# A change to a kernel

A Trainium2 kernel in Tile. Each change is traced through the code before it is run; then its result is given, and at the end why.

## The inputs

From the reference program:

~~~python
D_MODEL = 1024
BATCH = 1
SEQ = 512
DEPTH = 2
N_EVEN = (DEPTH + 1) // 2
N_ODD = DEPTH // 2
NORM_EPS = 1e-6
S5_WIDTH = D_MODEL // 2
S5_GROUP = 16
S5_GROUPS = S5_WIDTH // S5_GROUP
S5_STATE = 64
S5_DT_MIN = 1e-3
S5_DT_MAX = 1e-1
HG_WIDTH = D_MODEL // 2
HG_HEADS = 4
HG_KDIM = HG_WIDTH // HG_HEADS
HG_VDIM = HG_WIDTH // HG_HEADS
HG_CHUNK = 64
IN0_COLS = S5_WIDTH + 2 * HG_HEADS * HG_KDIM + 2 * HG_WIDTH
ATT_HEAD_DIM = 64
ATT_HEADS_PER_GROUP = 8
ATT_BRANCHES = ((128, 1), (512, 4), (2048, 16))
N_BRANCH = len(ATT_BRANCHES)
ATT_BLOCK = 128
ATT_GROUP_WIDTH = ATT_HEADS_PER_GROUP * ATT_HEAD_DIM
IN1_COLS = 3 * N_BRANCH * ATT_GROUP_WIDTH
ROT_DIM = ATT_HEAD_DIM // 4
ROPE_THETA = 500000.0
D_FF = 2816
CONV_W = 3
kernel_name = "hybrid_s5_hgrn2_dilated_convffn"
~~~

The reference program's inputs, by name, type and shape:

~~~text
x: float32 [1, 512, 1024]
positions: int32 [1, 512]
norm_mix: float32 [2, 1024]
norm_ffn: float32 [2, 1024]
norm_final: float32 [1024]
mix_w_in: float32 [1, 1024, 2560]
mix_w_out: float32 [1, 1024, 1024]
s5_A_re: float32 [1, 32, 64]
s5_A_im: float32 [1, 32, 64]
s5_log_dt: float32 [1, 32]
s5_B_re: float32 [1, 32, 64, 16]
s5_B_im: float32 [1, 32, 64, 16]
s5_C_re: float32 [1, 32, 16, 64]
s5_C_im: float32 [1, 32, 16, 64]
s5_D: float32 [1, 32, 16]
s5_glu_w: float32 [1, 512, 512]
s5_glu_b: float32 [1, 512]
hgrn_gamma: float32 [2, 512]
hgrn_norm: float32 [1, 512]
att_w_qkv: float32 [1, 1024, 4608]
att_w_o: float32 [1, 512, 1024]
ffn_w_in: float32 [2, 1024, 5632]
ffn_conv_w: float32 [2, 3, 5632]
ffn_conv_b: float32 [2, 5632]
ffn_w_out: float32 [2, 2816, 1024]
~~~

## The kernel

This version passes the check below. Parts that the changes do not touch are left out, as marked.

~~~python
import math
from contextlib import ExitStack
import numpy as np
import concourse.bass as bass
import concourse.tile as tile
from concourse import mybir
F32 = mybir.dt.float32
F32R = mybir.dt.float32r
I32 = mybir.dt.int32
AF = mybir.ActivationFunctionType
OP = mybir.AluOpType
D = 1024
T = 512
KD = 8
FF = 2816
NF = FF // 128
EPS = 1e-6
PI = math.pi
INV2PI = 1.0 / (2.0 * PI)
MAGIC = 12582912.0
C1 = 6.28125
C2 = 2.0 * PI - C1
TURN_HI = float(np.float32(INV2PI))
TURN_LO = INV2PI - TURN_HI
TWOPI = 6.283185
NEG = -1e30
BF = mybir.dt.bfloat16
LN2A = 0.693359375
LN2B = math.log(2.0) - LN2A
def _const():
# ... lines 31 to 40 left out
    for l in range(5):
        B = 1 << l
# ... lines 43 to 57 left out
MASK, COFF, CONST = _const()
NC1 = COFF["ident"][1]
class Weights:
    def __init__(self, k, ap, unit, first=0):
        self.k, self.ap, self.unit = k, ap, unit
        self.n = ap.shape[1] // unit
        self.per = max(1, 2048 // unit)
        self.at = 0
        self.stage, self.left, self.i = None, 0, 0
        self.first = first
    def load(self):
        k, u = self.k, self.unit
        n = 1 if self.at < self.first else min(self.per, self.n - self.at)
        self.stage, self.left, self.i = k.wst.tile([128, 2048], F32, name="stg"), n, 0
        k.nc.sync.dma_start(self.stage[:, :n * u], self.ap[:, self.at * u:(self.at + n) * u])
    def next(self):
        k, nc, u = self.k, self.k.nc, self.unit
        if self.left == 0:
            self.load()
        s = self.stage[:, self.i * u:(self.i + 1) * u]
        self.i, self.left = self.i + 1, self.left - 1
        hi = k.wsp.tile([128, 1024], F32R, name="whi")
        lo = k.wsp.tile([128, 1024], F32R, name="wlo")
        nc.scalar.activation(hi[:, :u], s, AF.Copy)
        nc.vector.tensor_tensor(lo[:, :u], s, hi[:, :u].bitcast(F32), op=OP.subtract)
        self.at += 1
        return hi, lo
class Chains:
    def __init__(self):
        self.live = []
    def add(self, chain):
        self.live.append(chain)
    def step(self):
        for c in list(self.live):
            if next(c, self) is self:
                self.live.remove(c)
    def drain(self):
        while self.live:
            self.step()
class Kernel:
    def __init__(self, tc, a, out, dbg=None, stop=None):
        self.tc, self.nc, self.a, self.out = tc, tc.nc, a, out
        self.dbg = dbg or (lambda *x: None)
        self.stop = stop
    def run(self):
        tc, nc = self.tc, self.nc
        with ExitStack() as ctx:
            P = lambda name, bufs=1, **kw: ctx.enter_context(tc.tile_pool(name=name, bufs=bufs, **kw))
# ... lines 106 to 111 left out
            self.cst = self.cp.tile([128, CONST.shape[1]], F32, name="cst")
            for name, (u, v) in COFF.items():
                setattr(self, name, self.cst[:, u:v])
            self.gn = self.cp.tile([128, 5, KD], F32, name="gn")
            nc.sync.dma_start(self.gn, self.a["gn"])
            self.s5a = self.cp.tile([128, 3, 32], F32, name="s5a")
            nc.scalar.dma_start(self.s5a, self.a["s5a"])
            nc.scalar.dma_start(self.cst[:, :NC1], self.a["cst"][:, :NC1])
            self.ones = self.cp.tile([128, 128], F32, name="ones")
# ... lines 121 to 128 left out
            self.final()
    def mm3(self, pt, sh, sl, mh, ml, first, last):
        mm = self.nc.tensor.matmul
        mm(pt, sh, mh, start=first, stop=False)
        mm(pt, sl, mh, start=False, stop=False)
        mm(pt, sh, ml, start=False, stop=last)
    def split(self, hi, lo, x, hi_out=None, lo_out=None):
        nc = self.nc
        nc.scalar.activation(hi, x, AF.Copy)
        nc.vector.tensor_tensor(lo, x, hi.bitcast(F32), op=OP.subtract)
    def accbank(self):
        return self.acc.tile([128, T], F32, name="pt")
    def auxbank(self):
        return self.aux.tile([128, T], F32, name="px")
    def rsqrt(self, y, x, pool, n):
        V = self.nc.vector
        t = pool.tile([128, n], F32, name="rqt")
        i = pool.tile([128, n], I32, name="rqi")
        V.tensor_scalar(i, x.bitcast(I32), -0.5, 1597463007.0, op0=OP.mult, op1=OP.add)
        g = i.bitcast(F32)
        for s in range(3):
            V.scalar_tensor_tensor(t, g, -0.5, g, op0=OP.mult, op1=OP.mult)
            V.tensor_tensor(t, t, x, op=OP.mult)
            V.scalar_tensor_tensor(y, t, 1.5, g, op0=OP.add, op1=OP.mult)
            g = y
    def norm(self, gi, split=True):
        self.ngi, self.nsplit = gi, split
        if split:
            self.xh = self.xp.tile([128, KD, T], F32R, name="xh")
            self.xl = self.xp.tile([128, KD, T], F32R, name="xl")
        else:
            self.hg = self.xp.tile([128, KD, T], F32, name="xh")
        self.ss = [self.xp.tile([128, T], F32, name=f"ss{i}") for i in range(2)]
    def norm_add(self, i, x, first=False):
# ... lines 163 to 168 left out
        sq = ss if i < 2 else self.xp.tile([128, T], F32, name=f"sq{i % 2}")
# ... lines 170 to 177 left out
    def rms_cols(self, classes=False):
        nc, ss = self.nc, self.ss
        n = 8 if classes else 4
        pn = self.auxbank()
        for b in range(n):
            for i in range(2):
                x = ss[i][:, 128 * b:128 * b + 128] if b < 4 else ss[i].rearrange("p (i r) -> p r i", r=4)[:, b - 4]
                nc.tensor.matmul(pn[:, b:b + 1], x, self.meanw, start=(i == 0), stop=(i == 1))
        rc = self.xp.tile([128, 8], F32, name="rc")
        ms = self.xp.tile([128, 8], F32, name="ms")
        nc.vector.tensor_scalar(ms[:, :n], pn[:, :n], EPS, None, op0=OP.add)
        self.rsqrt(rc[:, :n], ms[:, :n], self.xp, n)
        return rc
    def rms_rows(self, rc, copy=True):
        nc = self.nc
        pb = self.auxbank()
        for b in range(4):
            nc.tensor.transpose(pb[:, 128 * b:128 * b + 128], rc[:, b:b + 1].to_broadcast([128, 128]), self.ident)
        if not copy:
            return pb
        rs = self.xp.tile([128, T], F32, name="rs")
        nc.scalar.activation(rs, pb, AF.Copy)
        return rs
    def proj(self, w):
        xh, xl = self.xh, self.xl
        hi, lo = w.next()
        pt = self.accbank()
        for q in range(KD):
            b = slice(128 * q, 128 * q + 128)
            self.mm3(pt, hi[:, b], lo[:, b], xh[:, q], xl[:, q], q == 0, q == KD - 1)
        return pt
    def turns(self, r, x, tmp):
        V = self.nc.vector
        V.tensor_scalar(tmp, x, INV2PI, MAGIC, op0=OP.mult, op1=OP.add)
        V.tensor_scalar(tmp, tmp, -MAGIC, None, op0=OP.add)
        V.scalar_tensor_tensor(r, tmp, -C1, x, op0=OP.mult, op1=OP.add)
        V.scalar_tensor_tensor(r, tmp, -C2, r, op0=OP.mult, op1=OP.add)
        V.tensor_scalar(tmp, r, TURN_HI, None, op0=OP.mult)
        V.scalar_tensor_tensor(r, r, TURN_LO, tmp, op0=OP.mult, op1=OP.add)
        V.tensor_scalar(r, r, 0.5, -0.5, op0=OP.min, op1=OP.max)
    def frac(self, eng, x, tmp):
        eng.tensor_scalar(tmp, x, MAGIC, -MAGIC, op0=OP.add, op1=OP.add)
        eng.tensor_tensor(x, x, tmp, op=OP.subtract)
    def sincos(self, s, c, r, scale=TWOPI):
        A = self.nc.scalar
        A.activation(s, r, AF.Sin, scale=scale)
        A.activation(c, r, AF.Sin, scale=0.5 * TWOPI)
        A.activation(c, c, AF.Square)
        A.activation(c, c, AF.Copy, scale=-2.0, bias=1.0)
    def exp(self, out, x, pool, n):
        V = self.nc.vector
        t = lambda name, d=F32: pool.tile([128, n], d, name=name)
# ... lines 230 to 238 left out
        V.tensor_scalar(k, k, 127.0, 0.0, op0=OP.add, op1=OP.max)
        V.tensor_scalar(e, k, 8388608.0, None, op0=OP.mult)
        V.scalar_tensor_tensor(out, p, 1.0, e.bitcast(F32), op0=OP.add, op1=OP.mult)
    def layer0(self):
        tc, nc, a = self.tc, self.nc, self.a
        with ExitStack() as ctx:
            P = lambda name, bufs=1, **kw: ctx.enter_context(tc.tile_pool(name=name, bufs=bufs, **kw))
# ... lines 246 to 248 left out
            x = self.big.tile([128, KD, T], F32, name="H")
# ... lines 250 to 270 left out
            self.u = self.w1.tile([128, 4, T], F32, name="u")
            self.gate = [self.w1.tile([128, T], F32, name=f"gg{h}") for h in range(4)]
            self.v = self.w1.tile([128, 4, T], F32, name="v")
            ch = Chains()
            def gate(h):
                gg = self.gate[h]
                nc.vector.tensor_tensor(gg, self.proj(w), rs, op=OP.mult)
                nc.scalar.activation(gg, gg, AF.Silu)
            with tc.tile_pool(name="s50", bufs=2) as self.s5p, tc.tile_pool(name="s51", bufs=1) as self.s51:
# ... lines 280 to 297 left out
            with tc.tile_pool(name="mo", bufs=1) as mo:
                self.mh = mo.tile([128, KD, T], F32R, name="mh")
                self.ml = mo.tile([128, KD, T], F32R, name="ml")
                with tc.tile_pool(name="hg0", bufs=2) as self.hgp, tc.tile_pool(name="hg1", bufs=1) as self.hg1:
# ... lines 302 to 310 left out
                    self.h = h = self.big.tile([128, KD, T], F32, name="H")
# ... lines 312 to 318 left out
    def tmp(self):
        return self.wk.tile([128, T], F32, name="b", bufs=self.nb)
    def hgrn_small(self):
        nc, w1 = self.nc, self.hg1
        V = nc.vector
        t = lambda name, *s: w1.tile([128, *s], F32, name=name)
# ... lines 325 to 341 left out
        nc, xh, xl, rc = self.nc, self.xh, self.xl, self.rc
        pv = [self.accbank() for _ in range(4)]
# ... lines 344 to 355 left out
    def hgrn_head(self, h, pf, pq, rs):
        nc, wk = self.nc, self.hgp
        V, PL, mm = nc.vector, nc.gpsimd, nc.tensor.matmul
        t = lambda name, *s: wk.tile([128, *s], F32, name=name)
        f, k, q, Q, F = (t(n, T) for n in ("hf", "hk", "hq", "hQ", "hF"))
        V.tensor_tensor(f, pf, rs, op=OP.mult)
# ... lines 362 to 364 left out
        V.tensor_tensor(q, pq, rs, op=OP.mult)
        nc.scalar.activation(q, q, AF.Silu)
        V.tensor_tensor(Q, q, f, op=OP.mult)
# ... lines 368 to 381 left out
        for l in range(9):
            B = 1 << l
# ... lines 384 to 443 left out
        pt = self.auxbank()
# ... lines 445 to 447 left out
        gg = self.gate[h]
        V.scalar_tensor_tensor(gg, pt, self.hng[:, h:h + 1], gg, op0=OP.mult, op1=OP.mult)
        self.split(self.mh[:, 4 + h], self.ml[:, 4 + h], gg)
    def hgrn_inner(self, h, s1, m):
        nc = self.nc
        V = nc.vector
        V.tensor_tensor(m, s1, self.hmask[:, None, :].to_broadcast([128, 4, 112]), op=OP.mult)
        for l in range(5):
            B = 1 << l
            d = m[:, :, 80:112].rearrange("p c (n two b) -> p c n two b", two=2, b=B)[:, :, :, 1]
            V.tensor_tensor(d, d, m[:, :, 16 * l:16 * l + 16].rearrange("p c (n b) -> p c n b", b=B), op=OP.add)
        for s in range(4):
            r = slice(32 * s, 32 * s + 32)
            nc.gpsimd.tensor_copy(self.attd[h % 2][r, :, r], m[r, :, 80:112])
    def glu(self):
        nc = self.nc
        z = self.big.tile([128, KD, T], F32R, name="H")
        for i in range(4):
            self.split(z[:, i], z[:, 4 + i], self.u[:, i])
        gb = self.w1.tile([128, 4], F32, name="glub")
        nc.scalar.dma_start(gb, self.a["glub"])
        w = Weights(self, self.a["w_glu"], 512)
        for m in range(4):
            hi, lo = w.next()
            pt = self.accbank()
            for q in range(4):
                b = slice(128 * q, 128 * q + 128)
                self.mm3(pt, hi[:, b], lo[:, b], z[:, q], z[:, 4 + q], q == 0, q == 3)
            sg = self.tmp()
            nc.scalar.activation(sg, pt, AF.Sigmoid, bias=gb[:, m:m + 1])
            nc.vector.tensor_tensor(sg, sg, self.u[:, m], op=OP.mult)
            im = sg.rearrange("p (i m) -> p m i", i=8)
            nat = lambda x: x[:, m].rearrange("p (m i) -> p m i", i=8)
            self.split(nat(self.mh), nat(self.ml), im)
            yield
    def mix_out(self, w, k0, first):
        nc = self.nc
        for m in range(KD):
            hi, lo = w.next()
            pt = self.accbank()
            for q in range(4):
                b = slice(128 * q, 128 * q + 128)
                self.mm3(pt, hi[:, b], lo[:, b], self.mh[:, k0 + q], self.ml[:, k0 + q], q == 0, q == 3)
            if first:
                xr = self.tmp()
                nc.scalar.dma_start(xr, self.a["xT"][:, m])
                nc.vector.tensor_tensor(self.h[:, m], xr, pt, op=OP.add)
            else:
                nc.vector.tensor_tensor(self.h[:, m], self.h[:, m], pt, op=OP.add)
            yield m
    def s5_small(self):
        nc, a, w1 = self.nc, self.a, self.s51
        G = 32
        sp = self.s5a
        z = lambda name, *s: [w1.tile([128, *s], F32, name=f"{name}{i}") for i in range(2)]
        self.bb = w1.tile([128, 8, 48], F32, name="bb")
        self.ca, self.tz = z("ca", 8, 10, 16), z("tz", 8, 128)
        nc.gpsimd.memset(self.bb, 0.0)
        for i in range(2):
            nc.gpsimd.memset(self.ca[i][:, :, 0], 0.0)
            nc.gpsimd.memset(self.tz[i], 0.0)
        self.s5D = w1.tile([128, 4], F32, name="s5D")
        nc.scalar.dma_start(self.s5D, a["s5D"])
        are, aim, ldt = sp[:, 0], sp[:, 1], sp[:, 2]
        t = lambda name, *s: w1.tile([128, *s], F32, name=name)
        dt, la, ph, tmp = t("dt", G), t("la", G), t("ph", G), t("tmp", G)
        V = nc.vector
        self.exp(dt, ldt, w1, G)
        V.tensor_tensor(la, are, dt, op=OP.mult)
        V.tensor_tensor(ph, aim, dt, op=OP.mult)
        self.turns(ph, ph, tmp)
        jv = self.jv[:, None, :].to_broadcast([128, G, 9])
        ang, tm9, mag, sn, cs = (t(n, G, 9) for n in ("ang", "tm9", "mag", "sn", "cs"))
        V.tensor_tensor(ang, ph[:, :, None].to_broadcast([128, G, 9]), jv, op=OP.mult)
        self.frac(V, ang, tm9)
        V.memset(mag[:, :, 0:1], 1.0)
# ... lines 524 to 528 left out
        V.tensor_tensor(cs, cs, mag, op=OP.mult)
        V.tensor_tensor(sn, sn, mag, op=OP.mult)
# ... lines 531 to 533 left out
        V.tensor_tensor(den, are, are, op=OP.mult)
        V.tensor_tensor(t1, aim, aim, op=OP.mult)
        V.tensor_tensor(den, den, t1, op=OP.add)
# ... lines 537 to 539 left out
        V.tensor_tensor(cre, nr, are, op=OP.mult)
        V.tensor_tensor(t1, ni, aim, op=OP.mult)
        V.tensor_tensor(cre, cre, t1, op=OP.add)
        V.tensor_tensor(cre, cre, den, op=OP.mult)
        V.tensor_tensor(cim, ni, are, op=OP.mult)
        V.tensor_tensor(t1, nr, aim, op=OP.mult)
        V.tensor_tensor(cim, cim, t1, op=OP.subtract)
        V.tensor_tensor(cim, cim, den, op=OP.mult)
        self.cre = cre
        self.cims = t("cims", G)
        V.tensor_scalar(self.cims, cim, self.sgn, None, op0=OP.mult)
# ... lines 551 to 554 left out
        V.tensor_scalar(self.pims, sn, self.sgn, None, op0=OP.mult)
    def s5_in(self, ft, pt, rs):
        nc = self.nc
        ui = self.u[:, ft].rearrange("p (j m) -> p m j", j=8)
        nc.vector.tensor_tensor(ui, pt.rearrange("p (m j) -> p m j", j=8),
                                rs.rearrange("p (m j) -> p m j", j=8), op=OP.mult)
        d = self.dr.tile([8, 128, 64], F32, name="ud")
        nc.scalar.dma_start(d.rearrange("j p m -> p j m"), self.u[:, ft].rearrange("p (j m) -> p j m", j=8))
        U = self.s51.tile([128, 8, 64], F32, name=f"U{ft}")
        nc.scalar.dma_start(U, d.rearrange("j (c g) m -> (j c) g m", g=8))
        self.U.append(U)
    def s5_setup(self, ft):
        nc, a, wk, w1 = self.nc, self.a, self.s5p, self.s51
        gs = slice(8 * ft, 8 * ft + 8)
        V, PL = nc.vector, nc.gpsimd
        t = lambda name, *s, p=wk: p.tile([128, *s], F32, name=name)
        B = lambda ap, s: ap.to_broadcast([128, *s])
        raw = t("raw", 4, 8, 16, p=w1)
        nc.scalar.dma_start(raw, a["s5b"][:, ft])
        b1, b2, c1, c2 = (raw[:, i] for i in range(4))
        bb = self.bb
        bs, tb = t("bs", 8, 16, p=w1), t("tb", 8, 16, p=w1)
        bbm = bb[:, :, 16:32]
        cre = B(self.cre[:, gs, None], (8, 16))
        cim = B(self.cims[:, gs, None], (8, 16))
        V.tensor_tensor(bbm, b1, cre, op=OP.mult)
        V.tensor_tensor(tb, b2, cim, op=OP.mult)
        V.tensor_tensor(bbm, bbm, tb, op=OP.add)
        V.tensor_tensor(bs, b2, cre, op=OP.mult)
        V.tensor_tensor(tb, b1, cim, op=OP.mult)
        V.tensor_tensor(bs, bs, tb, op=OP.subtract)
        g1, g2 = t("g1", 8, 8, 16, p=w1), t("g2", 8, 8, 16, p=w1)
        dims = (8, 8, 16)
        PL.tensor_tensor(g1, B(bbm[:, :, None, :], dims), B(self.pre[:, gs, 7::-1][:, :, :, None], dims), op=OP.mult)
        PL.tensor_tensor(g2, B(bs[:, :, None, :], dims), B(self.pims[:, gs, 7::-1][:, :, :, None], dims), op=OP.mult)
        V.tensor_tensor(g1, g1, g2, op=OP.add)
        gt = t("gt", 8, 192)
        for h in range(2):
            px = self.auxbank()
            for q in range(4):
                nc.tensor.transpose(px[:, 128 * q:128 * q + 128], g1[:, 4 * h + q].rearrange("p j c -> p (j c)"), self.ident)
            pv = px.rearrange("p (q n) -> p q n", q=4)
            nc.scalar.activation(gt[:, 4 * h:4 * h + 4, 0:128], pv, AF.Copy)
            nc.scalar.activation(gt[:, 4 * h:4 * h + 4, 128:192], pv[:, :, 0:64], AF.Copy)
        ca, c_t = self.ca[ft % 2], w1.tile([128, 8, 9, 16], F32, name="g2")
        dims = (8, 9, 16)
        cam = ca[:, :, 1:10]
        PL.tensor_tensor(cam, B(c1[:, :, None, :], dims), B(self.pres[:, gs][:, :, :, None], dims), op=OP.mult)
        PL.tensor_tensor(c_t, B(c2[:, :, None, :], dims), B(self.pim[:, gs][:, :, :, None], dims), op=OP.mult)
        V.tensor_tensor(cam, cam, c_t, op=OP.subtract)
        tz = self.tz[ft % 2]
        for h in range(2):
            px = self.auxbank()
            pv = px.rearrange("p (q n) -> p q n", q=4)
            for q in range(4):
                for r in range(4):
                    g, n = 4 * h + q, 128 - 32 * r
                    for e in range(2):
                        nc.tensor.matmul(pv[32 * r:32 * r + 32, q, 0:n], bb[:, g, 16 - 16 * e:48 - 16 * e],
                                         ca[:, g, 1 - e:9 - e - 2 * r].rearrange("p d c -> p (d c)"),
                                         start=(e == 0), stop=(e == 1))
            for r in range(4):
                o = slice(32 * r, 32 * r + 32)
                nc.scalar.activation(tz[o, 4 * h:4 * h + 4, 32 * r:128], pv[o, :, 0:128 - 32 * r], AF.Copy)
        ang, tmp = (self.tmp().rearrange("p (g m) -> p g m", g=8) for _ in range(2))
        cs, sn, dec = (t(n, 8, 64) for n in ("cs64", "sn64", "dec"))
        PL.tensor_tensor(ang, B(self.psi[:, gs, None], (8, 64)), B(self.mv[:, None, :], (8, 64)), op=OP.mult)
        self.frac(PL, ang, tmp)
        self.sincos(sn, cs, ang, self.sgnt)
        PL.tensor_copy(dec, B(self.mag8[:, gs, None], (8, 64)))
        PL.memset(dec[:, :, 0:1], 0.0)
        return gt, ca, tz, cs, sn, dec
    def s5_chain(self, i, tables):
        if i:
            yield
        yield from self.s5_data(i, tables)
        yield
        tables = self.s5_setup(i + 2)
        yield
        yield from self.s5_data(i + 2, tables)
    def s5_data(self, ft, tables):
        nc = self.nc
        V, PL = nc.vector, nc.gpsimd
        gt, ca, tz, cs, sn, dec = tables
        U = self.U[ft]
        pa, pb = self.auxbank(), self.auxbank()
        for g in range(8):
            o = slice(64 * g, 64 * g + 64)
            nc.tensor.matmul(pa[:, o], gt[:, g, 0:128], U[:, g], start=True, stop=True)
            nc.tensor.matmul(pb[:, o], gt[:, g, 64:192], U[:, g], start=True, stop=True)
        f = lambda ap: ap.rearrange("p g m -> p (g m)")
        z, t2, zs = self.tmp(), self.tmp(), self.tmp()
        V.tensor_tensor(z, pa, f(cs), op=OP.mult)
        V.tensor_tensor(t2, pb, f(sn), op=OP.mult)
        V.tensor_tensor(z, z, t2, op=OP.add)
        V.tensor_tensor_scan(zs, f(dec), z, 0.0, op0=OP.mult, op1=OP.add)
        yield
        pz = self.auxbank()
        nc.tensor.matmul(pz, self.swap, zs, start=True, stop=True)
        X = self.tmp().rearrange("p (g m) -> p g m", g=8)
        PL.memset(X[:, :, 0:1], 0.0)
        z3 = lambda ap: ap.rearrange("p (g m) -> p g m", g=8)[:, :, 0:63]
        V.tensor_tensor(t2, pz, f(sn), op=OP.mult)
        PL.tensor_tensor(z, zs, f(cs), op=OP.mult)
        V.tensor_tensor(X[:, :, 1:64], z3(z), z3(t2), op=OP.subtract)
        yield
        py = self.auxbank()
        for g in range(8):
            o = py[:, 64 * g:64 * g + 64]
            nc.tensor.matmul(o, tz[:, g], U[:, g], start=True, stop=False)
            nc.tensor.matmul(o, ca[:, g, 2:10].rearrange("p d c -> p (d c)"), X[:, g], start=False, stop=True)
        ys = self.tmp()
        nc.scalar.activation(ys, py, AF.Copy)
        d = self.dr.tile([8, 128, 64], F32, name="yd")
        nc.scalar.dma_start(d.rearrange("i (c g) m -> (i c) (g m)", g=8), ys)
        yb = self.tmp()
        nc.scalar.dma_start(yb.rearrange("p (i m) -> p i m", i=8), d.rearrange("i p m -> p i m"))
        yield
        V.scalar_tensor_tensor(yb, self.u[:, ft], self.s5D[:, ft:ft + 1], yb, op0=OP.mult, op1=OP.add)
        nc.scalar.activation(self.u[:, ft], yb, AF.Gelu_apprx_tanh)
    def ffn(self, layer, gi):
        tc, nc, a, h = self.tc, self.nc, self.a, self.h
        V = nc.vector
        with tc.tile_pool(name="wkf", bufs=2) as self.wk, tc.tile_pool(name="ff1", bufs=1) as p1:
            self.nb = 5
            cw = p1.tile([128, 2 * NF, 4], F32, name="cw")
            nc.scalar.dma_start(cw, a["conv"][:, layer])
            ah = p1.tile([128, NF, T], F32R, name="ah")
            al = p1.tile([128, NF, T], F32R, name="al")
            hus = [p1.tile([128, T + 2], F32, name=f"hu{i}") for i in range(4)]
            for x in hus:
                nc.gpsimd.memset(x[:, 0:2], 0.0)
            w = Weights(self, a[f"w_f{layer}"], 1024)
            ahead = [self.proj(w) for _ in range(3)]
            rs = self.rms_rows(self.rms_cols())
            for j in range(NF):
                half = []
                for s in range(2):
                    f = 2 * j + s
                    x, pt, y = hus[f % 4], ahead.pop(0), self.tmp()
                    if f + 3 < 2 * NF:
                        ahead.append(self.proj(w))
                    V.tensor_tensor(x[:, 2:], pt, rs, op=OP.mult)
                    nc.scalar.activation(y, x[:, 2:], AF.Identity, scale=cw[:, f, 2:3], bias=cw[:, f, 3:4])
                    V.scalar_tensor_tensor(y, x[:, 1:T + 1], cw[:, f, 1:2], y, op0=OP.mult, op1=OP.add)
                    V.scalar_tensor_tensor(y, x[:, 0:T], cw[:, f, 0:1], y, op0=OP.mult, op1=OP.add)
                    half.append(y)
                nc.scalar.activation(half[0], half[0], AF.Silu)
                V.tensor_tensor(half[0], half[0], half[1], op=OP.mult)
                self.split(ah[:, j], al[:, j], half[0])
            w = Weights(self, a[f"w_g{layer}"], 1024)
            self.norm(gi, layer == 0)
            i = 8
            for m in range(KD):
                pt = self.accbank()
                for q in range(NF):
                    if i == 8:
                        (hi, lo), i = w.next(), 0
                    b = slice(128 * i, 128 * i + 128)
                    self.mm3(pt, hi[:, b], lo[:, b], ah[:, q], al[:, q], q == 0, q == NF - 1)
                    i += 1
                V.tensor_tensor(h[:, m], h[:, m], pt, op=OP.add)
                self.norm_add(m, h[:, m])
    def attention(self):
        tc, nc, a, h = self.tc, self.nc, self.a, self.h
        with ExitStack() as ctx:
            P = lambda name, bufs=1, **kw: ctx.enter_context(tc.tile_pool(name=name, bufs=bufs, **kw))
            self.p1, self.wk, self.dr = P("at1"), P("at2", 2), P("drat", 2, space=bass.MemoryType.DRAM)
            p1, self.nb = self.p1, 1
            self.rq = None
            self.rope_tables()
            self.abf = p1.tile([128, 4, 128], BF, name="abf")
            nc.vector.tensor_copy(self.abf[:, 0], self.ident)
            mask = p1.tile([128, 3, 128], F32, name="mask")
            nc.scalar.dma_start(mask, a["mask"])
            nc.vector.tensor_copy(self.abf[:, 1:4], mask)
            self.kp = [[p1.tile([128, T], F32, name=f"kp{i}{e}") for e in range(2)] for i in range(2)]
            for i in range(2):
                for e in range(2):
                    nc.gpsimd.memset(self.kp[i][e], 0.0)
            self.oh = p1.tile([128, 4, T], F32R, name="oh")
            self.ol = p1.tile([128, 4, T], F32R, name="ol")
            w = Weights(self, a["w_qkv"], 768)
            ch = Chains()
            for hp in range(4):
                pair = dict(mx=self.wk.tile([128, 3, 2, 4], F32, name="mx"), nm=self.wk.tile([128, 3, 2, 4], F32, name="nm"),
                            dn=self.wk.tile([128, 3, 2, 4], F32, name="dn"), v=[], p={})
                for g in range(3):
                    for qk in self.att_proj(g, w, pair):
                        ch.step()
                    ch.add(self.att_scores(hp, g, pair, qk))
                    if g == 2:
                        ch.add(self.att_merge(hp, pair))
            for _ in self.att_out(Weights(self, a["w_oa"], 384), 0, 3):
                ch.step()
            ch.drain()
            self.norm(3)
            for m in self.att_out(Weights(self, a["w_ob"], 1024), 3, 1):
                self.norm_add(m, h[:, m])
    def att_out(self, w, k0, n):
        nc, h = self.nc, self.h
        i, per = 0, w.unit // (128 * n)
        for m in range(KD):
            if m % per == 0:
                hi, lo = w.next()
            pt = self.accbank()
            for q in range(n):
                c = 128 * ((m % per) * n + q)
                b = slice(c, c + 128)
                self.mm3(pt, hi[:, b], lo[:, b], self.oh[:, k0 + q], self.ol[:, k0 + q], q == 0, q == n - 1)
            nc.vector.tensor_tensor(h[:, m], h[:, m], pt, op=OP.add)
            yield m
    def rope_tables(self):
        nc, p1 = self.nc, self.p1
        pi = p1.tile([128, 8], I32, name="posi")
        pf = p1.tile([128, 8], F32, name="posf")
        nc.scalar.dma_start(pi, self.a["pos"])
        nc.vector.tensor_copy(pf, pi)
        ang, tmp, sn, cs = (p1.tile([128, 8, 8], F32, name=n) for n in ("rang", "rtmp", "rsn", "rcs"))
        nc.vector.tensor_tensor(ang, pf[:, :, None].to_broadcast([128, 8, 8]),
                                self.freq[:, None, :].to_broadcast([128, 8, 8]), op=OP.mult)
        self.turns(ang, ang, tmp)
        self.sincos(sn, cs, ang)
        self.rsn, self.rcs = sn, cs
    def att_proj(self, g, w, pair):
        nc, wk, xh, xl = self.nc, self.wk, self.xh, self.xl
        V, PL, A = nc.vector, nc.gpsimd, nc.scalar
        t = lambda name, *s, **kw: wk.tile([128, *s], F32, name=name, **kw)
        c = 0 if g == 0 else 4
        blk = lambda x, q, b: x[:, q, 128 * b:128 * b + 128] if g == 0 else x[:, q].rearrange("p (i r) -> p r i", r=4)[:, b]
        pj = [self.accbank() for _ in range(4)]
        for u in range(4):
            hi, lo = w.next()
            for b in range(4):
                for j in range(2):
                    q, s = 2 * u + j, slice(384 * j, 384 * j + 384)
                    self.mm3(pj[b][:, 0:384], blk(xh, q, b), blk(xl, q, b), hi[:, s], lo[:, s], q == 0, q == KD - 1)
            if u < 3:
                yield
        if self.rq is None:
            self.rc = self.rms_cols(classes=True)
            self.rq = self.p1.tile([128, 8], F32, name="rq")
            nc.vector.tensor_scalar(self.rq, self.rc, 0.125, None, op0=OP.mult)
        rc, rq = self.rc, self.rq
        qk, v = t("qk", 4, 256), t(f"v{g}", 4, 128)
        for b in range(4):
            A.activation(qk[:, b, 0:128], pj[b][:, 0:128], AF.Copy, scale=rq[:, c + b:c + b + 1])
            V.tensor_scalar(qk[:, b, 128:256], pj[b][:, 128:256], rc[:, c + b:c + b + 1], None, op0=OP.mult)
            A.activation(v[:, b], pj[b][:, 256:384], AF.Copy, scale=rc[:, c + b:c + b + 1])
        pair["v"].append(v)
        hd = qk.rearrange("p b (n d) -> p b n d", d=64)
        x1, x2 = hd[:, :, :, 0:8], hd[:, :, :, 8:16]
        tb = lambda x: x[:, c:c + 4, None, :].to_broadcast([128, 4, 4, 8])
        r1, r2, r3, r4 = (t(n, 4, 4, 8, bufs=1) for n in ("r1", "r2", "r3", "r4"))
        PL.tensor_tensor(r1, x1, tb(self.rcs), op=OP.mult)
        PL.tensor_tensor(r2, x2, tb(self.rsn), op=OP.mult)
        PL.tensor_tensor(r3, x2, tb(self.rcs), op=OP.mult)
        PL.tensor_tensor(r4, x1, tb(self.rsn), op=OP.mult)
        PL.tensor_tensor(x1, r1, r2, op=OP.subtract)
        PL.tensor_tensor(x2, r3, r4, op=OP.add)
        yield qk
    def att_scores(self, hp, g, pair, qk):
        nc, wk = self.nc, self.wk
        V, PL, A, mm = nc.vector, nc.gpsimd, nc.scalar, nc.tensor.matmul
        t = lambda name, *s, **kw: wk.tile([128, *s], F32, name=name, **kw)
        ax = mybir.AxisListType.X
        mx, nm, dn, ps = pair["mx"], pair["nm"], pair["dn"], pair["p"]
        qT = t("qT", T)
        kp = self.kp[(3 * hp + g) % 2]
        for n in range(2):
            px = self.auxbank()
            for b in range(4):
                nc.tensor.transpose(px[:, 128 * b:128 * b + 128], qk[:, b, 128 * n:128 * n + 128], self.ident)
            if n == 0:
                V.tensor_copy(qT, px)
            else:
                A.activation(kp[0][0:64], px[0:64], AF.Copy)
                V.tensor_copy(kp[1][64:128], px[64:128])
        yield
        for e in range(2):
            m, n_, d = mx[:, g, e], nm[:, g, e], dn[:, g, e]
            if g == 0:
                p = t("p0", 4, 256, bufs=4)
                for i in range(2):
                    sc = self.auxbank().rearrange("p (b n) -> p b n", b=2)
                    for j in range(2):
                        b = 2 * i + j
                        lo_ = 128 if b == 0 else 0
                        mm(sc[:, j, lo_:], self.abf[:, 0], self.abf[:, 1 + lo_ // 128:3].rearrange("p a b -> p (a b)"), start=True, stop=False)
                        mm(sc[:, j, lo_:], qT[:, 128 * b:128 * b + 128], kp[e][:, 128 * b - 128 + lo_:128 * b + 128], start=False, stop=True)
                    if i == 0:
                        V.tensor_reduce(m[:, 0:1], sc[:, 0, 128:], axis=ax, op=OP.max)
                        V.tensor_reduce(m[:, 1:2], sc[:, 1], axis=ax, op=OP.max)
                    else:
                        V.tensor_reduce(m[:, 2:4], sc, axis=ax, op=OP.max)
                    V.tensor_scalar(n_[:, 2 * i:2 * i + 2], m[:, 2 * i:2 * i + 2], -1.0, None, op0=OP.mult)
                    for j in range(2):
                        b = 2 * i + j
                        lo_ = 128 if b == 0 else 0
                        A.activation(p[:, b, lo_:], sc[:, j, lo_:], AF.Exp, bias=n_[:, b:b + 1], accum_out=d[:, b:b + 1])
            else:
                p = t(f"p{g}", 4, 128, bufs=4)
                sb = self.auxbank()
                sc = sb.rearrange("p (b n) -> p b n", b=4)
                mm(sb, self.abf[:, 0], self.abf[:, 1 + g, None, :].to_broadcast([128, 4, 128]), start=True, stop=False)
                for b in range(4):
                    mm(sc[:, b], qT[:, 128 * b:128 * b + 128], kp[e][:, 128 * b:128 * b + 128], start=False, stop=(b == 3))
                V.tensor_reduce(m, sc, axis=ax, op=OP.max)
                V.tensor_scalar(n_, m, -1.0, None, op0=OP.mult)
                for b in range(4):
                    A.activation(p[:, b], sc[:, b], AF.Exp, bias=n_[:, b:b + 1], accum_out=d[:, b:b + 1])
            ps[g, e] = p
            yield
    def att_merge(self, hp, pair):
        nc, wk = self.nc, self.wk
        V, PL, A, mm = nc.vector, nc.gpsimd, nc.scalar, nc.tensor.matmul
        t = lambda name, *s, **kw: wk.tile([128, *s], F32, name=name, **kw)
        mx, dn, ps, vs = pair["mx"], pair["dn"], pair["p"], pair["v"]
        for _ in range(3):
            yield
        xc, xn, yc, yn = (t(n, 4, 4) for n in ("xc", "xn", "yc", "yn"))
        st = lambda x, i: x[:, :, 2 * i:2 * i + 2].rearrange("p b e -> p e b")
        e12, m12, tm = t("e12", 2, 2, 4), st(xc, 0), t("tm", 2, 4)
        V.tensor_tensor(m12, mx[:, 1], mx[:, 2], op=OP.max)
# ... lines 879 to 884 left out
        V.tensor_tensor(s12, s12, tm, op=OP.add)
        V.tensor_copy(st(xn, 0), mx[:, 0])
        V.tensor_copy(st(xn, 1), dn[:, 0])
        dc, dnn = self.dr.tile([T, 4], F32, name="dc"), self.dr.tile([T, 4], F32, name="dnn")
# ... lines 889 to 891 left out
        nc.sync.dma_start(yn, dc.rearrange("(b p) n -> p b n", p=128))
        yield
        wt = t("wt", 3, 2, 4)
        for own, other, i in ((xn, yn, 0), (xc, yc, 1)):
            M, ee = t("gM", 2, 4), t("gee", 2, 2, 4)
            V.tensor_tensor(M, st(own, 0), st(other, 0), op=OP.max)
            V.tensor_tensor(ee[:, 0], st(own, 0), M, op=OP.subtract)
            V.tensor_tensor(ee[:, 1], st(other, 0), M, op=OP.subtract)
            fe = ee.rearrange("p a e b -> p (a e b)")
            A.activation(fe, fe, AF.Exp)
            V.tensor_tensor(tm, ee[:, 0], st(own, 1), op=OP.mult)
            V.tensor_tensor(M, ee[:, 1], st(other, 1), op=OP.mult)
            V.tensor_tensor(M, M, tm, op=OP.add)
            V.reciprocal(M, M)
            V.tensor_tensor(wt[:, i], ee[:, 0], M, op=OP.mult)
        V.tensor_tensor(wt[:, 2], wt[:, 1], e12[:, 1], op=OP.mult)
        V.tensor_tensor(wt[:, 1], wt[:, 1], e12[:, 0], op=OP.mult)
        yield
        pT = {}
        flip = 0
        for e in range(2):
            for g in range(3):
                p, wv = ps[g, e], wt[:, g, e]
                if g == 0:
                    PL.tensor_tensor(p[:, 0, 128:], p[:, 0, 128:], wv[:, 0:1].to_broadcast([128, 128]), op=OP.mult)
                    PL.tensor_tensor(p[:, 1:4], p[:, 1:4], wv[:, 1:4, None].to_broadcast([128, 3, 256]), op=OP.mult)
                    blocks = [(b, j) for b in range(4) for j in range(2) if b or j]
                    src = lambda x: p[:, x[0], 128 * x[1]:128 * x[1] + 128]
                else:
                    PL.tensor_tensor(p, p, wv[:, :, None].to_broadcast([128, 4, 128]), op=OP.mult)
                    blocks = [(b, 0) for b in range(4)]
                    src = lambda x: p[:, x[0]]
                for i in range(0, len(blocks), 4):
                    part = blocks[i:i + 4]
                    px, o = self.auxbank(), t("pT", T, bufs=8)
                    for n, x in enumerate(part):
                        nc.tensor.transpose(px[:, 128 * n:128 * n + 128], src(x), self.ident)
                        pT[g, e, x] = o[:, 128 * n:128 * n + 128]
                    n = 128 * len(part)
                    if flip:
                        V.tensor_copy(o[:, :n], px[:, :n])
                    else:
                        A.activation(o[:, :n], px[:, :n], AF.Copy)
                    flip ^= 1
                yield
        on, oc = self.auxbank(), self.auxbank()
        for b in range(4):
            for e in range(2):
                s, hc = slice(64 * e, 64 * e + 64), slice(128 * b, 128 * b + 128)
                todo = [(on, 0, b - 1 + j, (b, j)) for j in range(2) if b or j]
                for i, (o, g, kb, x) in enumerate(todo):
                    mm(o[s, hc], vs[g][:, kb, s], pT[g, e, x], start=(i == 0), stop=(i == len(todo) - 1))
                for g in (1, 2):
                    mm(oc[s, hc], vs[g][:, b, s], pT[g, e, (b, 0)], start=(g == 1), stop=(g == 2))
        o = self.tmp()
        A.activation(o, on, AF.Copy)
        ov = o.rearrange("p (i r) -> p r i", r=4)
        V.tensor_tensor(ov, oc.rearrange("p (r i) -> p r i", r=4), ov, op=OP.add)
        self.split(self.oh[:, hp], self.ol[:, hp], o)
    def final(self):
        tc, nc, h = self.tc, self.nc, self.h
        with tc.tile_pool(name="wkl", bufs=8) as wk:
            rs = self.rms_rows(self.rms_cols(), copy=False)
            for i in range(KD):
                o = wk.tile([128, T], F32, name="o")
                nc.vector.tensor_tensor(o, self.hg[:, i], rs, op=OP.mult)
                (nc.scalar if i % 2 else nc.sync).dma_start(self.out[:, i], o)
def _blocks(W, ms, ks=None):
    W = np.asarray(W)
    out = []
    for m in ms:
        for k in (ks if ks is not None else range(W.shape[0] // 128)):
            out.append(W[128 * k:128 * k + 128, 128 * m:128 * m + 128])
    return np.concatenate(out, 1)
def _pack(inp):
    f = lambda n: np.asarray(inp[n])
    o = {"cst": CONST, "mask": MASK.reshape(128, 3, 128)}
    o["xT"] = f("x")[0].T.reshape(KD, 128, T).transpose(1, 0, 2)
    g = np.stack([f("norm_mix")[0], f("norm_ffn")[0], f("norm_mix")[1], f("norm_ffn")[1], f("norm_final")])
    o["gn"] = g.reshape(5, KD, 128).transpose(2, 0, 1)
    W = f("mix_w_in")[0]
    perm = np.arange(512).reshape(4, 8, 16).transpose(0, 2, 1).reshape(-1)
    u = W[:, :512][:, perm]
    bl = lambda c: _blocks(W[:, c:c + 128], [0])
    fq = [np.concatenate([bl(1024 + 128 * h), bl(512 + 128 * h)], 1) for h in range(4)]
    v = W[:, 1536:2048].reshape(KD, 128, 512).transpose(1, 0, 2).reshape(128, -1)
    o["w_mix"] = np.concatenate([*[_blocks(u, range(4), (2 * k, 2 * k + 1)) for k in range(4)], _blocks(W[:, 2048:], range(4)), v, *fq], 1)
    o["w_glu"] = _blocks(f("s5_glu_w")[0][perm][:, perm], range(4))
    o["glub"] = f("s5_glu_b")[0][perm].reshape(4, 128).T
    Wo = f("mix_w_out")[0]
    o["w_moa"] = _blocks(Wo[:512][perm], range(KD))
    o["w_mob"] = _blocks(Wo[512:], range(KD))
    o["gamma"] = f("hgrn_gamma").reshape(2, 4, 128).transpose(2, 0, 1)
    o["hng"] = f("hgrn_norm")[0].reshape(4, 128).T
    dup = lambda x: np.concatenate([x, x], 0)
    A = f("s5_A_re")[0], f("s5_A_im")[0], np.repeat(f("s5_log_dt")[0][:, None], 64, 1)
    o["s5a"] = np.stack([dup(x.T) for x in A], 1)
    cat = lambda x, y: np.concatenate([x, y], 0)
    br, bi = (f(n)[0].transpose(1, 0, 2) for n in ("s5_B_re", "s5_B_im"))
    cr, ci = (f(n)[0].transpose(2, 0, 1) for n in ("s5_C_re", "s5_C_im"))
    s5b = np.stack([cat(br, bi), cat(bi, br), cat(cr, ci), cat(ci, cr)], 1)
    o["s5b"] = s5b.reshape(128, 4, 4, 8, 16).transpose(0, 2, 1, 3, 4)
    o["s5D"] = f("s5_D")[0].reshape(512)[perm].reshape(4, 128).T
    order = [x for j in range(NF) for x in (j, NF + j)]
    cw = np.concatenate([f("ffn_conv_w"), f("ffn_conv_b")[:, None]], 1).reshape(2, 4, 2 * NF, 128)
    o["conv"] = cw.transpose(3, 0, 2, 1)[:, :, order]
    for l in range(2):
        o[f"w_f{l}"] = _blocks(f("ffn_w_in")[l], order)
        o[f"w_g{l}"] = _blocks(f("ffn_w_out")[l], range(KD))
    Wq = f("att_w_qkv")[0].reshape(KD, 128, 3, 3, 4, 128)
    o["w_qkv"] = Wq.transpose(1, 4, 3, 0, 2, 5).reshape(128, -1)
    Wo = f("att_w_o")[0]
    o["w_oa"] = _blocks(Wo, range(KD), range(3))
    o["w_ob"] = _blocks(Wo, range(KD), [3])
    pos = f("positions")[0]
    o["pos"] = np.concatenate([pos.reshape(4, 128).T, pos.reshape(128, 4)], 1)
    return {k: np.ascontiguousarray(v) for k, v in o.items()}
def kernel(**inputs):
    import concourse.bacc as bacc
    from concourse.bass_utils import run_bass_kernel_spmd
    nc = bacc.Bacc("TRN2", target_bir_lowering=False, num_devices=1)
    arrays = _pack(inputs)
    a = {n: nc.dram_tensor(n, x.shape, mybir.dt.from_np(x.dtype), kind="ExternalInput").ap() for n, x in arrays.items()}
    out = nc.dram_tensor("out", (128, KD, T), F32, kind="ExternalOutput").ap()
    with tile.TileContext(nc) as tc:
        Kernel(tc, a, out).run()
    r = run_bass_kernel_spmd(nc, [arrays], core_ids=[0])
    return np.ascontiguousarray(r.results[0]["out"].transpose(2, 1, 0).reshape(1, T, D))
~~~

## The check

Each version is built for the chip and then run in the instruction-level simulator with its race detector on. The run must end, and the outputs must be finite and agree with the reference within bounds. A version can fail by a data race, a semaphore race, a deadlock, NaN or inf, wrong values, a read of memory that it has not written, or a refusal by the build. The simulator fills memory that was never written with NaN and refuses most reads of bytes that still belong to an earlier tile. Tile gives a tile its slot at its first write; tiles of one tag take their slots in the order in which the code first writes them, while other ready work may be reordered; a deadlock over slots is found when the kernel is built. The race detector takes semaphore waits and drains, with what follows from them, as order. Queue order serves between TensorE's matmuls and transposes, except in the row-tile case below; on another engine it does not order a compute instruction's write after an earlier compute instruction's read, whatever the distance. It also counts as data races, when nothing orders them, two engines on one PSUM bank and 32-partition quadrant, reads included; two matmuls from different row tiles of one tiling mode into one bank and quadrant; and two Pool instructions in which different Q7 cores both read or both write the same 16 partitions, the cores being counted from each operand's start partition. A wait on an engine's compute instruction covers its earlier compute instructions. Most reads of SBUF or PSUM bytes last written under another tensor's name are refused, padding included.

## Change 1, to the kernel above

~~~diff
--- before.py
+++ after.py
@@ -603,19 +603,16 @@
         PL.tensor_tensor(c_t, B(c2[:, :, None, :], dims), B(self.pim[:, gs][:, :, :, None], dims), op=OP.mult)
         V.tensor_tensor(cam, cam, c_t, op=OP.subtract)
         tz = self.tz[ft % 2]
-        for h in range(2):
-            px = self.auxbank()
-            pv = px.rearrange("p (q n) -> p q n", q=4)
-            for q in range(4):
-                for r in range(4):
-                    g, n = 4 * h + q, 128 - 32 * r
-                    for e in range(2):
-                        nc.tensor.matmul(pv[32 * r:32 * r + 32, q, 0:n], bb[:, g, 16 - 16 * e:48 - 16 * e],
-                                         ca[:, g, 1 - e:9 - e - 2 * r].rearrange("p d c -> p (d c)"),
-                                         start=(e == 0), stop=(e == 1))
+        pv = self.auxbank()[:, 0:256].rearrange("p (q n) -> p q n", q=2)
+        for g in range(8):
+            for e in range(2):
+                nc.tensor.matmul(pv[32 * (g % 4):32 * (g % 4) + 32, g // 4], bb[:, g, 16 - 16 * e:48 - 16 * e],
+                                 ca[:, g, 1 - e:9 - e].rearrange("p d c -> p (d c)"), start=(e == 0), stop=(e == 1))
+        tv = tz.rearrange("p (q g) n -> p g q n", g=4)
+        for g in range(4):
             for r in range(4):
-                o = slice(32 * r, 32 * r + 32)
-                nc.scalar.activation(tz[o, 4 * h:4 * h + 4, 32 * r:128], pv[o, :, 0:128 - 32 * r], AF.Copy)
+                nc.scalar.activation(tv[32 * r:32 * r + 32, g, :, 32 * r:128],
+                                     pv[32 * g:32 * g + 32, :, 0:128 - 32 * r], AF.Copy)
         ang, tmp = (self.tmp().rearrange("p (g m) -> p g m", g=8) for _ in range(2))
         cs, sn, dec = (t(n, 8, 64) for n in ("cs64", "sn64", "dec"))
         PL.tensor_tensor(ang, B(self.psi[:, gs, None], (8, 64)), B(self.mv[:, None, :], (8, 64)), op=OP.mult)
@@ -739,12 +736,18 @@
             for hp in range(4):
                 pair = dict(mx=self.wk.tile([128, 3, 2, 4], F32, name="mx"), nm=self.wk.tile([128, 3, 2, 4], F32, name="nm"),
                             dn=self.wk.tile([128, 3, 2, 4], F32, name="dn"), v=[], p={})
+                last = hp == 3
+                if last:
+                    w = Weights(self, a["w_qkl"], 1024)
                 for g in range(3):
-                    for qk in self.att_proj(g, w, pair):
+                    for qk in self.att_proj(g, w, pair, not last):
                         ch.step()
                     ch.add(self.att_scores(hp, g, pair, qk))
                     if g == 2:
                         ch.add(self.att_merge(hp, pair))
+                if last:
+                    for _ in self.att_values(w, pair):
+                        ch.step()
             for _ in self.att_out(Weights(self, a["w_oa"], 384), 0, 3):
                 ch.step()
             ch.drain()
@@ -776,32 +779,59 @@
         self.turns(ang, ang, tmp)
         self.sincos(sn, cs, ang)
         self.rsn, self.rcs = sn, cs
-    def att_proj(self, g, w, pair):
-        nc, wk, xh, xl = self.nc, self.wk, self.xh, self.xl
+    def token_block(self, g, x, q, b):
+        return x[:, q, 128 * b:128 * b + 128] if g == 0 else x[:, q].rearrange("p (i r) -> p r i", r=4)[:, b]
+    def att_product(self, g, w, n):
+        pj = [self.accbank() for _ in range(4)]
+        per = w.unit // n
+        for u in range(KD // per):
+            hi, lo = w.next()
+            for j0 in range(0, per, 2):
+                for b in range(4):
+                    for j in (j0, j0 + 1):
+                        q, s = per * u + j, slice(n * j, n * j + n)
+                        self.mm3(pj[b][:, 0:n], self.token_block(g, self.xh, q, b), self.token_block(g, self.xl, q, b),
+                                 hi[:, s], lo[:, s], q == 0, q == KD - 1)
+                if q < KD - 1:
+                    yield
+        return pj
+    def att_values(self, w, pair):
+        nc, A, V = self.nc, self.nc.scalar, self.nc.vector
+        v = [self.wk.tile([128, 4, 128], F32, name=f"v{g}") for g in range(3)]
+        pair["v"] += v
+        pj = yield from self.att_product(1, w, 256)
+        for b in range(4):
+            A.activation(v[1][:, b], pj[b][:, 0:128], AF.Copy, scale=self.rc[:, 4 + b:5 + b])
+            V.tensor_scalar(v[2][:, b], pj[b][:, 128:256], self.rc[:, 4 + b:5 + b], None, op0=OP.mult)
+        yield
+        pt, vt = self.proj(w), self.tmp()
+        V.tensor_copy(vt, pt)
+        yield
+        px = self.auxbank()
+        for b in range(4):
+            nc.tensor.transpose(px[:, 128 * b:128 * b + 128], vt[:, 128 * b:128 * b + 128], self.ident)
+        for b in range(4):
+            A.activation(v[0][:, b], px[:, 128 * b:128 * b + 128], AF.Copy, scale=self.rc[:, b:b + 1])
+    def att_proj(self, g, w, pair, values):
+        nc, wk = self.nc, self.wk
         V, PL, A = nc.vector, nc.gpsimd, nc.scalar
         t = lambda name, *s, **kw: wk.tile([128, *s], F32, name=name, **kw)
         c = 0 if g == 0 else 4
-        blk = lambda x, q, b: x[:, q, 128 * b:128 * b + 128] if g == 0 else x[:, q].rearrange("p (i r) -> p r i", r=4)[:, b]
-        pj = [self.accbank() for _ in range(4)]
-        for u in range(4):
-            hi, lo = w.next()
-            for b in range(4):
-                for j in range(2):
-                    q, s = 2 * u + j, slice(384 * j, 384 * j + 384)
-                    self.mm3(pj[b][:, 0:384], blk(xh, q, b), blk(xl, q, b), hi[:, s], lo[:, s], q == 0, q == KD - 1)
-            if u < 3:
-                yield
+        pj = yield from self.att_product(g, w, 384 if values else 256)
         if self.rq is None:
             self.rc = self.rms_cols(classes=True)
             self.rq = self.p1.tile([128, 8], F32, name="rq")
             nc.vector.tensor_scalar(self.rq, self.rc, 0.125, None, op0=OP.mult)
         rc, rq = self.rc, self.rq
-        qk, v = t("qk", 4, 256), t(f"v{g}", 4, 128)
+        qk = t("qk", 4, 256)
         for b in range(4):
             A.activation(qk[:, b, 0:128], pj[b][:, 0:128], AF.Copy, scale=rq[:, c + b:c + b + 1])
             V.tensor_scalar(qk[:, b, 128:256], pj[b][:, 128:256], rc[:, c + b:c + b + 1], None, op0=OP.mult)
-            A.activation(v[:, b], pj[b][:, 256:384], AF.Copy, scale=rc[:, c + b:c + b + 1])
-        pair["v"].append(v)
+        if values:
+            v = t(f"v{g}", 4, 128)
+            for b in range(4):
+                A.activation(v[:, b], pj[b][:, 256:384], AF.Copy, scale=rc[:, c + b:c + b + 1])
+            pair["v"].append(v)
         hd = qk.rearrange("p b (n d) -> p b n d", d=64)
         x1, x2 = hd[:, :, :, 0:8], hd[:, :, :, 8:16]
         tb = lambda x: x[:, c:c + 4, None, :].to_broadcast([128, 4, 4, 8])
@@ -913,8 +943,8 @@
             for g in range(3):
                 p, wv = ps[g, e], wt[:, g, e]
                 if g == 0:
-                    PL.tensor_tensor(p[:, 0, 128:], p[:, 0, 128:], wv[:, 0:1].to_broadcast([128, 128]), op=OP.mult)
-                    PL.tensor_tensor(p[:, 1:4], p[:, 1:4], wv[:, 1:4, None].to_broadcast([128, 3, 256]), op=OP.mult)
+                    V.tensor_tensor(p[:, 0, 128:], p[:, 0, 128:], wv[:, 0:1].to_broadcast([128, 128]), op=OP.mult)
+                    V.tensor_tensor(p[:, 1:4], p[:, 1:4], wv[:, 1:4, None].to_broadcast([128, 3, 256]), op=OP.mult)
                     blocks = [(b, j) for b in range(4) for j in range(2) if b or j]
                     src = lambda x: p[:, x[0], 128 * x[1]:128 * x[1] + 128]
                 else:
@@ -999,7 +1029,12 @@
         o[f"w_f{l}"] = _blocks(f("ffn_w_in")[l], order)
         o[f"w_g{l}"] = _blocks(f("ffn_w_out")[l], range(KD))
     Wq = f("att_w_qkv")[0].reshape(KD, 128, 3, 3, 4, 128)
-    o["w_qkv"] = Wq.transpose(1, 4, 3, 0, 2, 5).reshape(128, -1)
+    Wq = Wq.transpose(1, 4, 3, 0, 2, 5)
+    o["w_qkv"] = Wq[:, :3].reshape(128, -1)
+    last = Wq[:, 3]
+    o["w_qkl"] = np.concatenate([last[:, :, :, :2].reshape(128, -1),
+                                 last[:, 1:, :, 2].transpose(0, 2, 1, 3).reshape(128, -1),
+                                 last[:, 0, :, 2].reshape(128, -1)], 1)
     Wo = f("att_w_o")[0]
     o["w_oa"] = _blocks(Wo, range(KD), range(3))
     o["w_ob"] = _blocks(Wo, range(KD), [3])
~~~

### Trace

**1. The hunks in order.**
- `s5_setup`: two aux banks become one 256-column view `pv`. There are 16 matmuls instead of 64, and 16 ScalarE copies through `tv`, a rearranged view of `tz`.
- `attention`: at `hp == 3`, a new stream `w_qkl` of unit 1024, a flag to `att_proj`, then `att_values`.
- `att_product`, `att_values`, `token_block`: new. They use acc banks (tag `pt`), one aux bank, tag `b`, and tags `v0` to `v2`.
- `att_proj`: width 384 or 256, with the `v` copy conditional.
- `att_merge`: two Pool multiplies move to VectorE.
- `_pack`: `w_qkv` keeps three head pairs; `w_qkl` is added.

**2. Are the `tz` values the same?** The old product for (g, r) used `bb[:, g, 16 - 16 * e:48 - 16 * e]` whatever r was, and `ca[:, g, 1 - e:9 - e - 2 * r]`. Only the column count depended on r. The new product takes 8 rows of 16, which is 128 columns, so its first 128 − 32r columns are the old result. Trips: g=0 goes to partitions 0–31, q=0; g=3 to 96–127, q=0; g=5 to 32–63, q=1; g=7 to 96–127, q=1. The view `"p (q g) n -> p g q n"` maps (g, q) to index 4q+g. For g=1, q=1 that is 5, the product at partitions 32–63. Copy r=3 puts columns 0:32 at `tz[96:128, 4q+g, 96:128]`, as before. The untouched lower part stays zero from `memset(self.tz[i], 0.0)`.

**3. PSUM in this hunk.** Can a second `start` destroy a sum? g=0 and g=4 share a bank and quadrant. The PSUM page of the Trainium skill says a `first_mm` clears bits and not data, over the bank on the written quadrants. Group 0 has both its matmuls before g=4 begins, and the groups use disjoint columns. In between, g=1 to 3 lie in other quadrants. All have K=128, so there is one row tile and several column tiles. The copies read both q halves of quadrant g, 0:128 at most, all written; columns 256:512 are never read. TensorE against ScalarE in this bank is one tile, so Tile serializes it.

**4. Is a ScalarE copy from quadrant g to quadrant r legal?** `tv[32 * r:32 * r + 32, ...]` and `pv[32 * g:32 * g + 32, ...]` have 32 partitions each and start on multiples of 32. Each operand carries its own start address, with partitions taken from dim 0. For ScalarE, the Trainium skill does not say that input and output must start together. Its VectorE held-instruction model keeps separate input and output start quadrants, which treats them as independent there. Both patterns are [32, 2, 128−32r] in fp32, within four dims. A small uncertainty remains.

**5. Packing.** `Wq` after the transpose is (p, hp, g, k, a, d). `Wq[:, :3]` gives 3·3·8·384 = 27648 columns, or 36 units of 768. Three pairs × 3 branches × 4 units consume 36, and with `per` 2 the final stage is empty when the stream changes. In `w_qkl`, q and k give 3·8·256 = 6144 columns, six units. The pair v1, v2 is ordered (k, g, d): 2048, two units. v0 is (k, d): 1024, one unit. That is nine units; the last load takes `min(2, 9 - 8)` = 1. Consumption is 2+2+2+2+1 = 9. A unit of 1024 fits `whi` exactly, and a stage holds 2048.

**6. `att_product`.** For n=384, `per` is 2, u runs 0 to 3, and q after each inner pass is 1, 3, 5, 7, so it yields three times. For n=256, `per` is 4 and u is 0, 1. With j0 = 0, 2, q ends at 1, 3, 5, 7; slices run from 0:256 to 768:1024. It again yields three times, and `start` comes at q=0 only. `hi` and `lo` live across one yield, but no chain calls `w.next()`. Each group has its own bank `pj[b]`. `pj = yield from` returns the list, and the last thing `att_proj` yields is `qk`, so four steps per branch remain.

**7. Could `vt` deadlock with `o` of a merge?** Both use `self.tmp()`, with `nb` = 1, and `vt` is held over a yield. Merge 2 is added after hp 2, g 2. Its calls are three empty, one of maxima, one of weights, six of transposes, then the twelfth with `o`. Head pair 3 has 3 × 4 = 12 steps, so `o` of merge 2 is traced before `att_values` starts. `att_values` gives five steps: three in the product, one after the copies, one after `vt`. Merge 3 is then only at its weights (`wt`), which use no `b`. Its `o` comes at its twelfth call, during `att_out`, after the transposes that free `vt`. The order per tag is o2, vt, o3, and it closes.

**8. Who writes the value tiles, and are they in place in time?** Merge 3 reads `vs[g]` at its twelfth call. `pair["v"] += v` extends the same list in place, in order v0, v1, v2, and the last write (v0) is traced after step 5. v1 and v2 take `pj` columns 0:128 and 128:256 with `rc` columns 4 to 7, matching `c = 4` and the strided token block. v0: `proj` gives [d, token], the transposes give [token, d], and `rc[:, b:b + 1]` scales each token, as with `c = 0`. `rc` is set at the first branch, and `norm(3)` replaces `xh` only later. One of the two slots of each `v` tag goes to hp 3 once merge 1 has finished.

**9. Banks in `att_values`.** Four acc tiles, then `proj` takes one more after the copies free the first; `pj` readers wait only on earlier merges. `px` is one aux tile, with its transposes and readers adjacent. ScalarE and VectorE reading one `pj[b]` is a same-tile bank pair, which Tile orders. `att_out(..., 0, 3)` reads `oh[0..2]`, traced by then. No new tag or larger shape arises.

**10. `att_merge` on VectorE.** `p[:, 0, 128:]` and `p[:, 1:4]` are SBUF fp32 starting at partition 0, as is `wv`, so both inputs share a quadrant. The update is in place with identical patterns. The unwritten `p[:, 0, 0:128]` is still skipped by `if b or j`. Tile supplies the cross-engine waits for the transposes.

**11. Weighing.** Index maps, unit counts, chain steps and slot order all agree. The riskiest new access is the quadrant-shifting ScalarE copy into `tv`. Its values are closed by `ca[:, g, 1 - e:9 - e]` giving the old prefix; its legality rests on separate start addresses. The left-out parts of `run` (pool counts) and `att_merge` are not guessed at. The forecast is that the version passes.

Verdict before the run: it passes the check (chance of passing: 88 in 100).

### Result

The version passed the check.

## Why change 1 passed

A near version read memory that it had not written, or went out of bounds:

~~~text
RuntimeError: Attempt to read data for sbuf tensor oh_5259 (id: 584) accessed memory that's potentially conflicting with
  - ah_2853 (line 679, 
~~~

From that version to this one:

~~~diff
--- before.py
+++ after.py
@@ -787,11 +787,12 @@
         for u in range(KD // per):
             hi, lo = w.next()
-            for b in range(4):
-                for j in range(per):
-                    q, s = per * u + j, slice(n * j, n * j + n)
-                    self.mm3(pj[b][:, 0:n], self.token_block(g, self.xh, q, b), self.token_block(g, self.xl, q, b),
-                             hi[:, s], lo[:, s], q == 0, q == KD - 1)
-            if u < KD // per - 1:
-                yield
+            for j0 in range(0, per, 2):
+                for b in range(4):
+                    for j in (j0, j0 + 1):
+                        q, s = per * u + j, slice(n * j, n * j + n)
+                        self.mm3(pj[b][:, 0:n], self.token_block(g, self.xh, q, b), self.token_block(g, self.xl, q, b),
+                                 hi[:, s], lo[:, s], q == 0, q == KD - 1)
+                if q < KD - 1:
+                    yield
         return pj
     def att_values(self, w, pair):
~~~

The fragile point is how many times the chains are stepped before `att_out(..., 0, 3)` reads `oh[0..2]`. By the printed yields, `att_merge` reaches its `split` into `self.oh[:, hp]` on its twelfth call: three empty, one of maxima, one of weights, six of transposes, then the last. Merge 2 is added after the third head pair, so its calls come from the last pair's steps.

In the near version a width of 256 with unit 1024 makes `per` 4. `if u < KD // per - 1:` then yields once per product, giving two steps per branch with `qk`, six for three branches. The value part adds three: one in the product, two after it. Nine calls come before the first `att_out` matmuls, so the split of `oh[:, 2]` is not yet traced. The message names `oh` against bytes of `ah`; that the slice is number 2 is likely, since the reader is not named.

Here `for j0 in range(0, per, 2):` with `if q < KD - 1:` yields after q = 1, 3 and 5. That gives four steps per branch and twelve in all, so merge 2 writes its slice before the value part, which adds five more. The rule comes from the code's tracing order and the message.

The trace in hindsight. The forecast was right. Step 6 (three yields at either width) and step 7 (twelve steps for twelve calls) decided it, and step 9 applied them to `oh[0..2]`. Recounted: 3 × 4 = 12, then 5 more. The near version has 3 × 2 + 3 = 9. 

The twelve calls in steps 7 and 8 count printed yields only, since part of `att_merge` is left out. Step 9's bank order leans on pool counts left out of `run`. The pass settles, for the checker, the copy between quadrants doubted in step 4 and the order o2, vt, o3; on the chip that copy is not run.

To carry over. When a change to weight-unit size or loop nesting alters how often a generator yields, recount the steps it gives to pending chains against the calls they need before their results are first read.
